# A change to a kernel

A Trainium2 kernel in raw Bass. Each change is traced through the code before it is run; then its result is given, and at the end why.

## The inputs

From the reference program:

~~~python
D_MODEL = 1024
BATCH = 1
SEQ = 1024
DEPTH = 1
DEC_BATCH = 8
DEC_SEQ = 8
PAST_LEN = 256
PAGE_SIZE = 128
N_META = 16
HEAD_DIM = 64
D_ATT = D_MODEL // 2
N_HEADS = D_ATT // HEAD_DIM
D_SSM = D_MODEL // 4
SSM_GROUP = 16
N_SSM_GROUPS = D_SSM // SSM_GROUP
SSM_STATE = 64
D_POOL = D_MODEL // 4
POOL_WINDOWS = (2, 4, 8, 16)
POOL_GROUP = D_POOL // len(POOL_WINDOWS)
POOL_BUF = max(POOL_WINDOWS) - 1
D_IN = 3 * D_ATT + N_HEADS + D_SSM + D_POOL
Q_BLOCK = 128
SCALE = HEAD_DIM ** -0.5
N_EXPERTS = 16
N_EXPERT_GROUPS = 4
EXPERTS_PER_GROUP = N_EXPERTS // N_EXPERT_GROUPS
TOP_K = 2
D_EXPERT = D_MODEL // 4
ALPHA = (2 * DEPTH) ** 0.25
BETA = (8 * DEPTH) ** -0.25
LN_EPS = 1e-5
NEG_INF = -1e30
DT_MIN = 1e-3
DT_MAX = 1e-1
kernel_name = 'hybrid_fox_s5_pool_moe_step'
~~~

The reference program's inputs, by name, type and shape:

~~~text
x_prompt: float32 [1, 1024, 1024]
x_sample: float32 [8, 8, 1024]
cache_k: float32 [20, 1, 128, 8, 64]
cache_v: float32 [20, 1, 128, 8, 64]
cache_logf: float32 [20, 1, 128, 8]
page_table: int32 [8, 2]
state_ssm_re: float32 [8, 1, 16, 64]
state_ssm_im: float32 [8, 1, 16, 64]
state_pool: float32 [8, 1, 15, 256]
meta_tokens: float32 [16, 1024]
ln0_g: float32 [1024]
ln0_b: float32 [1024]
w_in: float32 [1, 1024, 2056]
b_forget: float32 [1, 8]
ssm_lam_re: float32 [1, 16, 64]
ssm_lam_im: float32 [1, 16, 64]
ssm_log_dt: float32 [1, 16]
ssm_b_re: float32 [1, 16, 64, 16]
ssm_b_im: float32 [1, 16, 64, 16]
ssm_c_re: float32 [1, 16, 16, 64]
ssm_c_im: float32 [1, 16, 16, 64]
ssm_d: float32 [1, 256]
w_glu: float32 [1, 256, 256]
b_glu: float32 [1, 256]
w_pool: float32 [1, 4, 64, 64]
s_pool: float32 [1, 256]
w_out: float32 [1, 1024, 1024]
ln1_g: float32 [1, 1024]
ln1_b: float32 [1, 1024]
w_router: float32 [1024, 16]
b_router: float32 [16]
w_gate: float32 [1, 16, 1024, 256]
w_up: float32 [1, 16, 1024, 256]
w_down: float32 [1, 16, 256, 1024]
ln2_g: float32 [1, 1024]
ln2_b: float32 [1, 1024]
~~~

## The kernel

This version passes the check below. Parts that the changes do not touch are left out, as marked.

~~~python
import math
from contextlib import ExitStack, contextmanager
import concourse.bass as bass
from concourse import mybir
F32 = mybir.dt.float32
I32 = mybir.dt.int32
ALU = mybir.AluOpType
ACT = mybir.ActivationFunctionType
AX = mybir.AxisListType.X
P = 128
D = 1024
KD = D // P
# ... lines 13 to 16 left out
TOK = NPR + NSA
NT = (TOK + P - 1) // P
# ... lines 19 to 21 left out
DS = DPL = D // 4
# ... lines 23 to 34 left out
E, EG, DE = 16, 4, 256
MAIN, REM = 128, 32
CAP = MAIN + REM
NOV = 2 * TOK // (CAP + 1)
# ... lines 39 to 45 left out
class Link:
    def __init__(self, eng, sem):
        self.eng, self.sem, self.n = eng, sem, 0
    def __call__(self, ins):
        self.n += 1
        ins.then_inc(self.sem, 1)
        self.eng.wait_ge(self.sem, self.n)
# ... lines 53 to 62 left out
def hybrid_step(nc, A, O):
    ctx = ExitStack()
    with ctx:
# ... lines 66 to 80 left out
        bank = [duo[i // 2][:, 512 * (i % 2):512 * (i % 2) + 512] for i in range(8)]
# ... lines 82 to 88 left out
        gb = sb("gb", [P, 2, D])
# ... lines 90 to 94 left out
        arena = sb("arena", [P, AR])
        x_park = nc.dram_tensor("x_park", (NT, P, D), F32).ap()
        gate_sums = nc.dram_tensor("gate_sums", (2, H, TP), F32).ap()
        x_slots = nc.dram_tensor("x_slots", (E * CAP + 2 * TP, D), F32).ap()
        y_park = nc.dram_tensor("y_park", (E * CAP + 2 * TP + 2 * P, D), F32).ap()
# ... lines 100 to 143 left out
        with phase() as (mem, block):
# ... lines 145 to 147 left out
            xin = ([mixT[:, :, :].rearrange("p k t -> p (k t)")[:, D * s:D * (s + 1)] for s in range(4)]
                   + [U4_flat[:, D * s:D * (s + 1)] for s in range(2)])
# ... lines 150 to 269 left out
            def _(pool):
# ... lines 271 to 275 left out
                pool.sem_inc(s_ids, 1)
# ... lines 277 to 367 left out
            def _(act):
                S = nc.scalar
                chain = Link(act, s_a)
                def centre(t):
                    s = t % XSL
                    act.wait_ge(s_var, t + 1)
                    S.activation(st[s][:, 15:16], st[s][:, 14:15], ACT.Sqrt).then_inc(s_std, 1)
                    act.wait_ge(s_nb, t + 1)
                    S.activation(xin[s], xin[s], ACT.Identity, bias=st[s][:, 17:18],
                                 scale=st[s][:, 16:17]).then_inc(s_cen, 1)
                def copy_out(t):
                    for half in range(2):
                        act.wait_ge(s_turned, 2 * t + half + 1)
                        S.copy(xT[:, 4 * half:4 * half + 4, t * P:(t + 1) * P],
                               bank[half][:, :].rearrange("p (k t) -> p k t", k=4)).then_inc(s_copied, 1)
                def take(c, u):
# ... lines 384 to 387 left out
                    if u < 2:
                        S.copy(uT[:, m, c0:c0 + cn], src[:, 0:cn]).then_inc(s_free, 1)
                        return
                    pn = min(cn, NPR - c0)
                    ins = S.copy(line[:, m, PBUF + c0:PBUF + c0 + pn], src[:, 0:pn])
                    if c0 + cn > NPR:
                        ins = S.copy(
# ... lines 395 to 397 left out
                for t in range(NT):
                    centre(t)
                    if t == 1:
                        act.wait_ge(s_x, 1)
                        chain(S.activation(par[:, DT, :], par[:, LDT, :], ACT.Exp))
                    if t == 3:
                        act.wait_ge(s_x, 3)
                        chain(S.activation(par[:, MAG:MAG + 2, :], par[:, LRDT:LRDT + 2, :], ACT.Exp))
                        chain(S.activation(par[:, COS:COS + 2, :], par[:, ANG:ANG + 2, :], ACT.Sin))
# ... lines 407 to 419 left out
                chain(S.activation(soft[:, :, :], lfT[:, :, :], ACT.Abs))
                chain(S.activation(soft[:, :, :], soft[:, :, :], ACT.Exp, scale=-1.0))
                chain(S.activation(soft[:, :, :], soft[:, :, :], ACT.Ln, bias=1.0))
# ... lines 423 to 425 left out
            def _(dve):
# ... lines 427 to 451 left out
                def cmul(outr, outi, ar, ai, br, bi, t0, t1):
                    V.tensor_tensor(t0, ar, br, ALU.mult)
                    chain(V.tensor_tensor(t1, ai, bi, ALU.mult))
                    chain(V.tensor_tensor(outr, t0, t1, ALU.subtract))
# ... lines 456 to 475 left out
                def angles():
# ... lines 477 to 483 left out
                    chain(V.tensor_scalar(p_(KT, 2), p_(KT, 2), ROUND, None, ALU.subtract))
# ... lines 485 to 501 left out
                def input_gain():
# ... lines 503 to 512 left out
                    chain(V.tensor_tensor(p_(GI), p_(T0), p_(T1), ALU.subtract))
# ... lines 514 to 523 left out
                def block_matrices():
                    dve.wait_ge(s_pm, 4)
                    for (powers, nk, base, dst, sign_im) in ((wback, L, Bbar, Wbd, 1), (pw, L + 1, Craw, CA, -1)):
# ... lines 527 to 532 left out
                        for r in range(2):
# ... lines 534 to 537 left out
                            for g in range(2):
                                sl = slice(64 * g, 64 * g + 64)
                                out = dst[:, r, :, :].rearrange("p q (k n) -> p q k n", k=nk)
                                ins = V.tensor_tensor(out[sl, :, :, 16 * g:16 * g + 16], pr[0][sl], pr[1][sl],
                                                      ALU.add if r == 1 and sign_im > 0 else ALU.subtract)
# ... lines 543 to 591 left out
                V.scalar_tensor_tensor(lfT[:, :, :], lfT[:, :, :], 0.0, soft[:, :, :], ALU.min,
                                       ALU.subtract).then_inc(s_lf, 1)
# ... lines 594 to 609 left out
        with phase() as (mem, block):
# ... lines 611 to 614 left out
            s_tb = sem("s_T_built")
# ... lines 616 to 655 left out
            def _(pe):
# ... lines 657 to 676 left out
                last.then_inc(s_tb, 1)
# ... lines 678 to 712 left out
            def _(act):
                for b in range(4):
                    act.wait_ge(s_wt, b + 1)
                    nc.scalar.copy(WT[:, 2 * b:2 * b + 2, :, :].rearrange("p q r n -> p (q r n)"),
                                   bank[b][:, :]).then_inc(s_wc, 1)
                for n in range(2 * NPAIR):
                    act.wait_ge(s_in, n + 1)
                    nc.scalar.copy(Sin[:, n % 2, n // 2, :], bank[n % 4][:, 0:CH]).then_inc(s_ic, 1)
                def values(t):
                    act.wait_ge(s_vm, t + 1)
                    nc.scalar.copy(v_tok[:, t, :], bank[t % 4][:, :]).then_inc(s_vc, 1)
# ... lines 724 to 735 left out
            def _(dve):
                V = nc.vector
                chain = Link(dve, s_v)
                dve.wait_ge(s_tb, 1)
# ... lines 740 to 760 left out
                for h, xin_, xout in ((0, xq, [Xi[r][:, :, :, 1] for r in range(2)]),
                                      (1, [Xi[r][:, :, :, 1] for r in range(2)], fq)):
                    for r in range(2):
                        V.tensor_tensor(t_[0], A4[0], xin_[r], ALU.mult)
                        chain(V.tensor_tensor(t_[1], A4[1], xin_[1 - r], ALU.mult))
                        chain(V.tensor_tensor(t_[0], t_[0], t_[1], ALU.subtract if r == 0 else ALU.add))
# ... lines 767 to 775 left out
                chain(turn(S_, Xn, (ALU.add, ALU.subtract)))
# ... lines 777 to 783 left out
                turn(Xn, S_, (ALU.subtract, ALU.add)).then_inc(s_xs, 1)
# ... lines 785 to 791 left out
        with phase() as (mem, block):
# ... lines 793 to 903 left out
            def _(dve):
# ... lines 905 to 923 left out
                def average(m, half, sums, w):
                    r = slice(64 * half, 64 * half + 64)
                    chain(V.tensor_tensor(sums[r, PBUF:2 * PBUF], sums[r, PBUF:2 * PBUF], fix[r, m, :], ALU.mult))
                    V.scalar_tensor_tensor(pooled[r, m, 0:NPR], sums[r, PBUF:PBUF + NPR], 1.0 / w,
                                           line[r, m, PBUF:PBUF + NPR], ALU.mult, ALU.subtract)
                    def new(x):
                        return x.rearrange("p (b r) -> p b r", b=BS)[:, :, PBUF:PBUF + TS]
                    return V.scalar_tensor_tensor(
                        pooled[r, m, NPR:TOK].rearrange("p (b r) -> p b r", b=BS), new(sums[r, PBUF + NPR:LINE]),
                        1.0 / w, new(line[r, m, PBUF + NPR:LINE]), ALU.mult, ALU.subtract)
# ... lines 934 to 954 left out
        W_O_AT = AR - KD * D
        w_oh = [arena[:, W_O_AT + KD * 512 * (1 - n):W_O_AT + KD * 512 * (2 - n)].rearrange("p (k n) -> p k n", k=KD)
                for n in range(2)]
        with phase() as (mem, block):
# ... lines 959 to 1086 left out
            def _(sp):
# ... lines 1088 to 1099 left out
                for n, (dst, r0, span) in enumerate(((x_slots, 0, E * CAP // 2), (x_slots, E * CAP // 2, E * CAP // 2),
                                                     (y_park, E * CAP, TP), (y_park, E * CAP + TP, TP + 2 * P))):
                    for r in range(r0, r0 + span, 4 * P):
                        nr = min(4 * P, r0 + span - r)
                        sp.dma_start(dst[r:r + nr, :].rearrange("(p a) d -> p (a d)", p=P),
                                     fill[:, 0:nr * D // P]).then_inc(s_fill[n % 2], 16)
# ... lines 1106 to 1233 left out
            def copy_turned(eng, copy, h, i, t, bl, u, n):
                q = nq(t)
                eng.wait_ge(s_T[h], n)
                if t == NT - 1:
                    copy(pt[u % 2][h][:, 0:(len(bl) - 1) * q], bank[4 + h][:, 0:(len(bl) - 1) * q])
                    w = NPR - bl[-1] * P
                    last = copy(pt[u % 2][h][0:w, (len(bl) - 1) * q:len(bl) * q],
                                bank[4 + h][0:w, (len(bl) - 1) * q:len(bl) * q])
                else:
                    last = copy(pt[u % 2][h][:, 0:len(bl) * q], bank[4 + h][:, 0:len(bl) * q])
                last.then_inc(s_cp[h], 1)
            @block.scalar
            def _(act):
                S = nc.scalar
                taken = [0]
                def exps(i, t, h):
# ... lines 1250 to 1254 left out
                    S.activation(row, row, ACT.Exp, bias=mx[0:q, 2 * t + h, len(parts(t)) - 1:len(parts(t))], scale=-1.0,
                                 accum_out=lsum[0:q, 2 * t + h:2 * t + h + 1]).then_inc(s_ex, 1)
                def keys(i):
                    for g in (0, 2):
# ... lines 1259 to 1263 left out
                        if g == 0:
                            last = S.copy(k_tok[:, 0:4, :], bank[4][:, :].rearrange("p (t n) -> p t n", t=4))
                        else:
                            last = S.copy(k_tok[0:META + NSA, 8, :], bank[4][0:META + NSA, 0:P])
                        last.then_inc(s_cp[0], 1)
                def inverses(i, grp):
# ... lines 1270 to 1275 left out
                    S.copy(inv[:, 0:w], bank[4][:, 0:w]).then_inc(s_cp[0], 1)
                def turned_block(i, t, bl, u):
                    taken[0] += 1
                    copy_turned(act, S.copy, 0, i, t, bl, u, taken[0])
# ... lines 1280 to 1412 left out
        ov_tab = sb("ov_tab", [1, NOV], I32)
        ov_n = sb("ov_n", [1, 1], I32)
        ov_e = sb("ov_e", [P, NOV])
        ov_cur = sb("ov_cur", [P, 1])
        ov_idx = sb("ov_idx", [P, 2], I32)
        slotf = sb("slotf", [P, NT, 2])
        ov_of = sb("ov_of", [P, NT, 2])
        ov_t = sb("ov_t", [P, 2])
        dump = sb("dump", [P, 2])
        with phase() as (mem, block):
# ... lines 1423 to 1464 left out
            def small(*shape):
                n = math.prod(shape)
                ap = arena[:, cursor[0]:cursor[0] + n]
                cursor[0] += n
                if len(shape) == 1:
# ... lines 1470 to 1476 stand in the diff
            aff, biased, both = (small(NT, E) for _ in range(3))
            masked = biased
            sel = small(NT * 2, E).rearrange("p (t c) e -> p t c e", c=2)
            scr = small(NT * 2, E).rearrange("p (t c) e -> p t c e", c=2)
# ... lines 1481 to 1486 left out
            pref4, pref16, cap16, end16, e16, nth = small(NG4), small(E), small(E), small(E), small(E), small(NOV)
            tokrow, away = small(NT, 2), small(NT, 2)
            cnt, nov, upto_ = small(E), small(E), small(E)
            hot = small(NOV, E)
# ... lines 1491 to 1499 left out
            xg = [arena[:, at + D * n:at + D * (n + 1)] for n in range(2)]
            xr = arena[:, at + 2 * D:at + 3 * D]
            ys = [arena[:, at + D * (3 + n):at + D * (4 + n)] for n in range(2)]
            yr = arena[:, at + 5 * D:at + 6 * D]
            sil = [arena[:, at + 6 * D + 2 * CAP * n:at + 6 * D + 2 * CAP * (n + 1)] for n in range(2)]
            assert at + 6 * D + 4 * CAP <= AR
            mall = mixT[:, :, :].rearrange("p k t -> p (k t)")
            xall = mall[:, 0:5 * KD * CAP].rearrange("p (s k n) -> p s k n", s=5, k=KD)
            at = 5 * KD * CAP
            hid = [mall[:, at + 2 * CAP * n:at + 2 * CAP * (n + 1)].rearrange("p (j n) -> p j n", j=2) for n in range(6)]
# ... lines 1510 to 1512 left out
            h_all = xT[:, :, :].rearrange("p k t -> p (k t)").rearrange("p (t d) -> p t d", d=D)
            SLOTS = 8
            ya = [arena[:, D * s:D * (s + 1)] for s in range(SLOTS)]
            yb = [arena[:, D * (SLOTS + s):D * (SLOTS + s + 1)] for s in range(SLOTS)]
# ... lines 1517 to 1551 left out
            s_v = sem("c_vector_chain")
# ... lines 1553 to 1561 left out
            s_lc = sem("c_logits_taken")
# ... lines 1563 to 1566 left out
            s_sl = sem("t_slots")
            s_sct = sem("t_rows_scattered")
            s_tb = sem("t_overflow_table")
            s_oi = sem("o_index_ready")
            s_oq = sem("o_index_chain")
            s_of = sem("o_output_taken")
            s_ox = sem("o_rows_turned")
            s_oc = sem("o_rows_copied")
            s_ow = sem("o_weights")
            s_ogu = sem("o_gate_up")
            s_os = sem("o_silu")
            s_oh = sem("o_hidden")
            s_od = sem("o_down")
            s_oA = sem("o_output_low")
            s_oD = sem("o_output_high")
# ... lines 1582 to 1599 left out
            s_yo = [sem(f"e_output_stored{n}") for n in range(2)]
# ... lines 1601 to 1610 left out
            s_nb2 = sem("f_bias")
            s_cen2 = sem("f_centred")
            s_gn2 = sem("f_gained")
            s_y = sem("f_output_ready")
            s_o = [sem(f"f_output_stored{s}") for s in range(SLOTS)]
# ... lines 1616 to 1624 stand in the diff
                sp.dma_start(ptab[:, :], A["page_table"].rearrange("(a b) j -> a (b j)", a=1)).then_inc(s_tab, 16)
                sp.dma_start(w_oh[1], A["w_out"][0].rearrange("(k p) n -> p k n", p=P)[:, :, 512:D]).then_inc(s_wob, 16)
                def load_x(t):
                    sp.dma_start(h_all[:, t, :], x_park[t]).then_inc(s_x[t % 3], 16)
                def load_past(b):
# ... lines 1630 to 1635 left out
                    for j in range(NPAGE):
                        page = sp.value_load(ptab[0:1, b * NPAGE + j:b * NPAGE + j + 1], min_val=0, max_val=NPOOL - 1)
                        for key, src, dst in (("l", cl, lc), ("k", ck, kc), ("v", cv, vc)):
                            sp.dma_start(dst[s][:, j, :], src[bass.ds(page, 1), :, :].rearrange("a p n -> p (a n)")
# ... lines 1640 to 1642 left out
                def load_gate(e):
                    if e >= 2:
                        sp.wait_ge(s_gt, e - 1)
                    sp.dma_start(w_gu[e % 2][:, 0:DW], gate_src[e]).then_inc(s_gw[e % 2], 16)
                def load_up(e):
                    if e >= 2:
                        sp.wait_ge(s_up, e - 1)
                    sp.dma_start(w_gu[e % 2][:, DW:2 * DW], up_src[e]).then_inc(s_uw[e % 2], 16)
                def load_down(e):
                    if e >= 5:
                        sp.wait_ge(s_dn, out_no(4 * ((e - 5) // 4) + 3) + 2)
                    sp.dma_start(w_dn[e % 5].rearrange("p (j d) -> p j d", j=2), down_src[e]).then_inc(s_dw[e % 5], 16)
                def load_rows(e):
                    if e >= 2:
                        sp.wait_ge(s_xt, 2 * turn_no(e - 2) + 2)
                    sp.dma_start(xg[e % 2], x_slots[e * CAP:e * CAP + MAIN, :]).then_inc(s_xg[e % 2], 16)
                def load_rest(g):
                    if g >= 1:
                        sp.wait_ge(s_xt, 2 * (5 * (g - 1)) + 2)
                    for n in range(4):
                        at = (4 * g + n) * CAP + MAIN
                        sp.dma_start(xr[REM * n:REM * (n + 1), :], x_slots[at:at + REM, :]).then_inc(s_xr, 16)
                def store(e):
                    sp.wait_ge(s_yA, out_no(e) + 1)
                    sp.wait_ge(s_yD, out_no(e) + 1)
                    sp.dma_start(y_park[e * CAP:e * CAP + MAIN, :], ys[e % 2]).then_inc(s_yo[e % 2], 16)
                def store_rest(g):
                    sp.wait_ge(s_yA, out_no(4 * g + 3) + 2)
                    sp.wait_ge(s_yD, out_no(4 * g + 3) + 2)
                    for n in range(4):
                        at = (4 * g + n) * CAP + MAIN
                        sp.dma_start(y_park[at:at + REM, :], yr[REM * n:REM * (n + 1), :]).then_inc(s_yr, 16)
# ... lines 1675 to 1684 left out
                load_gate(0)
                load_up(0)
# ... lines 1687 to 1693 left out
                load_gate(1)
                load_up(1)
                load_down(0)
                load_down(1)
                sp.wait_ge(s_h, NT)
                sp.dma_start(gb[:, 0, :], bcast_rows(A["ln2_g"][0], P)).then_inc(s_g2[0], 16)
                sp.dma_start(gb[:, 1, :], bcast_rows(A["ln2_b"][0], P)).then_inc(s_g2[1], 16)
                sp.wait_ge(s_sct, 16 * 2 * NT)
                load_rest(0)
# ... lines 1703 to 1708 stand in the diff
                    sp.sem_inc(s_hold, 1)
                    sp.dma_start(w_dn[2], gate_src[bass.ds(e, 1), :, :].rearrange("a p n -> p (a n)")).then_inc(s_ow, 16)
                    sp.dma_start(w_dn[3], up_src[bass.ds(e, 1), :, :].rearrange("a p n -> p (a n)")).then_inc(s_ow, 16)
                    sp.dma_start(w_dn[4].rearrange("p (j d) -> p j d", j=2),
                                 down_src[bass.ds(e, 1), :, :, :].rearrange("a p j d -> p (a j) d")).then_inc(s_ow, 16)
                def done(n):
# ... lines 1715 to 1741 stand in the diff
                    sp.wait_ge(s_y, t + 1)
                    if t == 0:
                        sp.dma_start(yp[0:P - META, :], h_all[META:P, t, :]).then_inc(s_o[s], 16)
                    elif t < NT - 1:
# ... lines 1746 to 1753 left out
            def _(pe):
# ... lines 1755 to 1779 left out
                def route(t):
                    pe.wait_ge(s_hc, 2 * t + 2)
                    if t >= 1:
                        pe.wait_ge(s_lc, t)
# ... lines 1784 to 1790 stand in the diff
                    last.then_inc(s_lg, 1)
# ... lines 1792 to 1798 stand in the diff
                    T.matmul(bank[B_LG][:, TOT:TOT + w], all1, flat, start=True, stop=True).then_inc(s_rk, 1)
                def turn_past(b):
                    s, use = b % 2, b // 2 + 1
                    for j in range(NPAGE):
# ... lines 1803 to 1850 left out
                def waited():
                    pe.sem_inc(s_holdp, 1)
                def body(i):
                    pe.wait_ge(s_ow, i * 48 + 48)
                    waited()
                    for t in range(NT):
                        n = i * NT + t
                        for half in range(2):
                            for k in range(4):
                                last = T.transpose(bank[4 + half][:, k * P:(k + 1) * P],
                                                   h_all[:, t, 4 * half + k::KD], ident[:, :])
                        last.then_inc(s_ox, 1)
                        pe.wait_ge(s_oc, n * 2 + 2)
                        waited()
                        for which in range(2):
                            for j in range(2):
                                for k in range(KD):
                                    last = T.matmul(bank[which][:, P * j:P * (j + 1)],
                                                    w_dn[2 + which][:, k * DE + j * P:k * DE + (j + 1) * P],
                                                    xall[:, 4, k, 0:P], start=(k == 0), stop=(k == KD - 1))
                        last.then_inc(s_ogu, 1)
                        pe.wait_ge(s_oh, n + 1)
                        pe.wait_ge(s_oA, n + 1)
                        pe.wait_ge(s_oD, n + 1)
                        waited()
                        for half in range(2):
                            for j in range(2):
                                last = T.matmul(bank[6 + half], hid[5][:, j, 0:P],
                                                w_dn[4][:, j * D + 512 * half:j * D + 512 * half + 512],
                                                start=(j == 0), stop=(j == 1))
                        last.then_inc(s_od, 1)
# ... lines 1882 to 1888 left out
                def gate_or_up(e, which):
                    for j in range(2):
                        for k in range(KD):
                            last = T.matmul(bank[2 * (e % 2) + which][:, CAP * j:CAP * (j + 1)],
                                            w_gu[e % 2][:, DW * which + k * DE + j * P:DW * which + k * DE + (j + 1) * P],
                                            xall[:, e % 5, k, :], start=(k == 0), stop=(k == KD - 1))
                    return last
                def down(e):
# ... lines 1897 to 1901 left out
                    for half in range(2):
                        for j in range(2):
                            last = T.matmul(bank[6 + half], hid[e % 6][:, j, 0:MAIN],
                                            w_dn[e % 5][:, j * D + 512 * half:j * D + 512 * half + 512],
                                            start=(j == 0), stop=(j == 1))
                    last.then_inc(s_dn, 1)
                def down_rest(g):
                    pe.wait_ge(s_yA, out_no(4 * g + 3) + 1)
                    pe.wait_ge(s_yD, out_no(4 * g + 3) + 1)
                    for half in range(2):
                        for j in range(2):
                            for n in range(4):
                                e = 4 * g + n
                                last = T.matmul(bank[6 + half][REM * n:REM * (n + 1), :], hid[e % 6][:, j, MAIN:CAP],
                                                w_dn[e % 5][:, j * D + 512 * half:j * D + 512 * half + 512],
# ... lines 1917 to 1919 left out
                for t in range(NT):
# ... lines 1921 to 1936 left out
                    if t == 5:
                        pe.wait_ge(s_pc, 11)
                        ranks(0)
                    if t < BS:
# ... lines 1941 to 1956 stand in the diff
                turn_rows(1, xg[0])
                for e in range(E):
                    pe.wait_ge(s_gw[e % 2], 16 * (e // 2 + 1))
                    pe.wait_ge(s_xc, 2 * turn_no(e) + 2)
# ... lines 1961 to 1973 left out
                        turn_rows(turn_no(e + 1), xg[(e + 1) % 2])
                    if e >= 1:
                        down(e - 1)
                down(E - 1)
# ... lines 1978 to 1983 stand in the diff
                    pe.wait_ge(s_dg, 2 * t + 2)
                    pe.wait_ge(s_ya[s], 16 * (t // SLOTS + 1))
                    pe.wait_ge(s_yb[s], 16 * (t // SLOTS + 1))
                    if t >= 4:
# ... lines 1988 to 1995 left out
            def _(act):
                S = nc.scalar
                def centre(t):
                    s = t % 3
                    act.wait_ge(s_var, t + 1)
                    S.activation(ln[s][:, 15:16], ln[s][:, 14:15], ACT.Sqrt).then_inc(s_std, 1)
                    act.wait_ge(s_nb, t + 1)
                    S.activation(h_all[:, t, :], h_all[:, t, :], ACT.Identity, bias=ln[s][:, 17:18],
                                 scale=ln[s][:, 16:17]).then_inc(s_cen, 1)
                def h_turned(t):
                    if t >= 2:
                        act.wait_ge(s_lg, t - 1)
                    for half in range(2):
                        act.wait_ge(s_ht, 2 * t + half + 1)
                        S.copy(hT[t % 2][:, 4 * half:4 * half + 4, :],
                               bank[B_HT + half].rearrange("p (k n) -> p k n", k=4)).then_inc(s_hc, 1)
                def take_logits(t):
                    act.wait_ge(s_lg, t + 1)
                    S.activation(el[:, t, :], bank[B_LG][:, 0:E], ACT.Exp, scale=-1.0).then_inc(s_lc, 1)
                def keys(b):
                    if b >= 1:
                        act.wait_ge(s_sc, b)
                    for c in range(2):
                        act.wait_ge(s_kt, b * 2 + (c + 1))
                        S.copy(kT[:, 2 * c:2 * c + 2, 0:PAST],
                               bank[B_K[c]][:, :].rearrange("p (a n) -> p a n", a=2)).then_inc(s_kc, 1)
                for t in range(NT + 1):
                    if t >= 1:
                        centre(t - 1)
                    if t < BS:
                        keys(t)
                        act.wait_ge(s_mx, t + 1)
                        S.activation(pr_[0:64, :], bank[B_SC][0:64, 0:NK], ACT.Exp, bias=st[0:64, 0, 0:1],
                                     accum_out=st[0:64, 1, 0:1]).then_inc(s_ex, 1)
                    if t >= 1:
                        h_turned(t - 1)
                    if t < BS:
                        act.wait_ge(s_tt, t + 1)
                        S.copy(pT[:, 0:128], bank[B_PT][:, 0:128])
# ... lines 2035 to 2054 stand in the diff
                        S.copy(xall[:, e % 5, 4 * half:4 * half + 4, 0:MAIN],
                               bank[4 + half].rearrange("p (k n) -> p k n", k=4)).then_inc(s_xc, 1)
                def copy_rest(g):
                    for half in range(2):
                        act.wait_ge(s_xt, 2 * 5 * g + half + 1)
                        src = bank[4 + half].rearrange("p (k n) -> p k n", k=4)
                        for n in range(4):
                            last = S.copy(xall[:, (4 * g + n) % 5, 4 * half:4 * half + 4, MAIN:CAP],
                                          src[:, :, REM * n:REM * (n + 1)])
                        last.then_inc(s_xc, 1)
                def low(no, dst):
                    act.wait_ge(s_dn, no + 1)
                    S.copy(dst[:, 0:512], bank[6]).then_inc(s_yA, 1)
                copy_rest(0)
                copy_rows(0)
                for e in range(E):
# ... lines 2071 to 2073 left out
                    S.activation(sil[e % 2], bank[2 * (e % 2)][:, 0:2 * CAP], ACT.Silu).then_inc(s_si, 1)
# ... lines 2075 to 2083 left out
                    if e >= 1:
                        if e >= 3:
                            act.wait_ge(s_yo[(e - 1) % 2], 16 * ((e - 1) // 2))
                        low(out_no(e - 1), ys[(e - 1) % 2])
                act.wait_ge(s_yo[(E - 1) % 2], 16 * ((E - 1) // 2))
# ... lines 2089 to 2094 stand in the diff
                for u in range(NT):
                    s = u % SLOTS
                    rows = slice(0, min(P, TOK - u * P))
                    act.wait_ge(s_var2, u + 1)
                    S.activation(st2[s][rows, 15:16], st2[s][rows, 14:15], ACT.Sqrt).then_inc(s_std2, 1)
                    act.wait_ge(s_nb2, u + 1)
                    S.activation(h_all[rows, u, :], h_all[rows, u, :], ACT.Identity, bias=st2[s][rows, 17:18],
                                 scale=st2[s][rows, 16:17]).then_inc(s_cen2, 1)
            @block.gpsimd
            def _(pool):
# ... lines 2105 to 2118 left out
                chain(G.iota(nth, [[1, NOV]], base=1, channel_multiplier=0, **imp))
                chain(G.iota(tokrow, [[2 * P, NT], [1, 2]], base=E * CAP, channel_multiplier=2, **imp))
                chain(G.iota(dump[:, :], [[1, 2]], base=E * CAP + 2 * TP, channel_multiplier=2, **imp))
                def scatter(b):
                    pool.wait_ge(s_sl, b + 1)
                    for t in range(*BATCH[b]):
                        rows = min(P, TOK - t * P)
                        for c in range(2):
                            G.indirect_dma_start(
                                out=x_slots, out_offset=bass.IndirectOffsetOnAxis(ap=slot_i[0:rows, t, c:c + 1], axis=0),
                                in_=h_all[0:rows, t, :], in_offset=None).then_inc(s_sct, 16)
                pool.wait_ge(s_gb[1], 16)
                for t in range(NT):
                    pool.wait_ge(s_gn, t + 1)
                    G.tensor_tensor(h_all[:, t, :], h_all[:, t, :], gb[:, 1, :], ALU.add).then_inc(s_h, 1)
                    if t == 5:
# ... lines 2135 to 2140 stand in the diff
                        n = i * NT + t
                        pool.wait_ge(s_oA, n + 2)
                        pool.sem_inc(s_holdg, 1)
                        pool.wait_ge(s_oD, n + 2)
                        pool.sem_inc(s_holdg, 1)
                        pool.wait_ge(s_oi, n + 1)
                        pool.sem_inc(s_holdg, 1)
                        for c in range(2):
                            G.indirect_dma_start(out=y_park,
                                                 out_offset=bass.IndirectOffsetOnAxis(ap=ov_idx[:, c:c + 1], axis=0),
                                                 in_=ys[0], in_offset=None).then_inc(s_oy, 16)
                        pool.wait_ge(s_oy, n * 32 + 32)
                        pool.sem_inc(s_of, 1)
                overflow(pool, lambda: pool.sem_inc(s_of, 1), body, lambda n: None)
                def gather(t):
# ... lines 2156 to 2159 left out
                    for c, (dst, sm_) in enumerate(((ya, s_ya), (yb, s_yb))):
                        G.indirect_dma_start(out=dst[s][0:rows, :], out_offset=None, in_=y_park,
                                             in_offset=bass.IndirectOffsetOnAxis(ap=slot_i[0:rows, t, c:c + 1], axis=0)
                                             ).then_inc(sm_[s], 16)
                for n in range(2):
                    pool.wait_ge(s_yo[n], 16 * E // 2)
# ... lines 2166 to 2176 left out
            def _(dve):
# ... lines 2178 to 2236 left out
                def choose(b):
                    t0, t1 = BATCH[b]
                    n = t1 - t0
                    ts = slice(t0, t1)
                    dve.wait_ge(s_lc, t1)
                    chain(V.tensor_scalar(aff[:, ts, :], el[:, ts, :], 1.0, None, ALU.add))
                    chain(V.reciprocal(aff[:, ts, :], aff[:, ts, :]))
                    tt(biased[:, ts, :], aff[:, ts, :], outer(br[:, :], n), ALU.add)
                    b4 = biased[:, ts, :].rearrange("p t (g e) -> p (t g) e", e=EG)
                    pq = pairs[:, 0:n * NG4, :]
                    V.tensor_tensor(pq[:, :, 0:3], b4[:, :, 0:3], b4[:, :, 1:4], ALU.add)
                    V.tensor_tensor(pq[:, :, 3:5], b4[:, :, 0:2], b4[:, :, 2:4], ALU.add)
                    tt(pq[:, :, 5:6], b4[:, :, 0:1], b4[:, :, 3:4], ALU.add)
                    gs, k4, bs = gscore[:, 0:n, :], key4[:, 0:n, :], best[:, 0:n]
                    chain(V.tensor_reduce(gs.rearrange("p t g -> p (t g)"), pq, AX, ALU.max))
                    chain(V.tensor_reduce(bs, gs, AX, ALU.max))
                    tt(k4, gs, inner(bs, NG4), ALU.is_ge)
                    tt(k4, k4, outer(pref4, n), ALU.mult)
                    chain(V.tensor_reduce(bs, k4, AX, ALU.max))
                    tt(k4, k4, inner(bs, NG4), ALU.is_equal)
                    g4 = k4.rearrange("p t g -> p (t g)")
                    mk, sc = masked[:, ts, :], scr[:, ts, 0, :]
                    m4 = mk.rearrange("p t (g e) -> p (t g) e", e=EG)
                    tt(m4, b4, inner(g4, EG), ALU.mult)
                    chain(V.tensor_scalar(k4, k4, -NEG, NEG, ALU.mult, ALU.add))
                    tt(m4, m4, inner(g4, EG), ALU.add)
                    for c in range(2):
                        pick = sel[:, ts, c, :]
                        chain(V.tensor_reduce(bs, mk, AX, ALU.max))
                        tt(pick, mk, inner(bs, E), ALU.is_ge)
                        tt(pick, pick, outer(pref16, n), ALU.mult)
                        chain(V.tensor_reduce(bs, pick, AX, ALU.max))
                        tt(pick, pick, inner(bs, E), ALU.is_equal)
                        if c == 0:
                            chain(V.scalar_tensor_tensor(mk, pick, 3 * NEG, mk, ALU.mult, ALU.add))
                    tt(both[:, ts, :], sel[:, ts, 0, :], sel[:, ts, 1, :], ALU.add)
                    V.tensor_tensor(both[:, ts, :], both[:, ts, :], inner(valid[:, ts], E), ALU.mult).then_inc(s_both, 1)
                    tt(scr[:, ts, :, :], sel[:, ts, :, :], aff[:, ts, :].unsqueeze(2).to_broadcast([P, n, 2, E]), ALU.mult)
                    chain(V.tensor_reduce(wsel[:, ts, :], scr[:, ts, :, :], AX, ALU.add))
                    tt(wsum[:, ts], wsel[:, ts, 0], wsel[:, ts, 1], ALU.add)
                    chain(V.reciprocal(wsum[:, ts], wsum[:, ts]))
                    tt(wsel[:, ts, :], wsel[:, ts, :], inner(wsum[:, ts], 2), ALU.mult)
                def slots(b):
                    t0, t1 = BATCH[b]
                    n = t1 - t0
                    ts = slice(t0, t1)
                    dve.wait_ge(s_rk, b + 1)
                    for t in range(t0, t1):
                        at = TOT + (t - t0) * E
                        tt(prior[:, t + 1, :], prior[:, t, :], bank[B_LG][:, at:at + E], ALU.add)
                    tt(rank[:, ts, :], prior[:, ts, :],
                       bank[B_LG][:, RK:RK + n * E].rearrange("p (t e) -> p t e", e=E), ALU.add)
                    tt(past[:, ts, :], rank[:, ts, :], outer(end16, n), ALU.is_ge)
                    chain(V.scalar_tensor_tensor(rank[:, ts, :], past[:, ts, :], BIG, rank[:, ts, :], ALU.mult, ALU.add))
                    tt(scr[:, ts, :, :], sel[:, ts, :, :], rank[:, ts, :].unsqueeze(2).to_broadcast([P, n, 2, E]), ALU.mult)
                    chain(V.tensor_reduce(slotf[:, ts, :], scr[:, ts, :, :], AX, ALU.add))
                    tt(away[:, ts, :], tokrow[:, ts, :], slotf[:, ts, :], ALU.subtract)
                    chain(V.scalar_tensor_tensor(away[:, ts, :], slotf[:, ts, :], BIG, away[:, ts, :], ALU.is_ge, ALU.mult))
                    tt(slotf[:, ts, :], slotf[:, ts, :], away[:, ts, :], ALU.add)
                    V.tensor_copy(slot_i[:, ts, :], slotf[:, ts, :]).then_inc(s_sl, 1)
                def overflow_table():
                    tt(cnt, prior[:, NT, :], cap16, ALU.subtract)
                    chain(V.tensor_scalar(nov, cnt, float(CAP), None, ALU.is_gt))
                    chain(V.tensor_tensor_scan(upto_, all1[:, 0:E], nov, 0.0, ALU.mult, ALU.add))
                    tt(hot, outer(upto_, NOV), inner(nth, E), ALU.is_equal)
                    tt(cnt, nov, e16, ALU.mult)
                    tt(hot, hot, outer(cnt, NOV), ALU.mult)
                    chain(V.tensor_reduce(ov_e[:, :], hot, AX, ALU.add))
                    tt(scr, sel, e16.unsqueeze(1).unsqueeze(1).to_broadcast([P, NT, 2, E]), ALU.mult)
                    chain(V.tensor_reduce(ov_of[:, :, :], scr, AX, ALU.add))
                    chain(V.scalar_tensor_tensor(ov_of[:, :, :], slotf[:, :, :], float(E * CAP), ov_of[:, :, :],
                                                 ALU.is_ge, ALU.mult))
                    V.tensor_scalar(ov_tab[:, :], ov_e[0:1, :], -1.0, 0.0, ALU.add, ALU.max)
                    V.tensor_copy(ov_n[:, :], upto_[0:1, E - 1:E]).then_inc(s_tb, 1)
# ... lines 2311 to 2321 left out
                for t in range(NT):
# ... lines 2323 to 2329 left out
                    if t == 4:
                        choose(0)
                    if t == 5:
                        slots(0)
                    if t == 7:
                        choose(1)
                    if t == 8:
                        slots(1)
# ... lines 2338 to 2367 stand in the diff
                for e in range(E):
                    if e >= 5 and e % 4 == 1:
                        g = (e - 5) // 4
                        if g >= 1:
# ... lines 2372 to 2377 left out
                    V.tensor_tensor(hid[e % 6].rearrange("p j n -> p (j n)"), sil[e % 2],
                                    bank[2 * (e % 2) + 1][:, 0:2 * CAP], ALU.mult).then_inc(s_hid, 1)
                    if e >= 1:
                        if e >= 3:
                            dve.wait_ge(s_yo[(e - 1) % 2], 16 * ((e - 1) // 2))
                        high(out_no(e - 1), ys[(e - 1) % 2])
                dve.wait_ge(s_yo[(E - 1) % 2], 16 * ((E - 1) // 2))
# ... lines 2385 to 2390 stand in the diff
                    dve.wait_ge(s_cen2, t + 1)
                    V.tensor_tensor(h_all[rows, t, :], h_all[rows, t, :], gb[rows, 0, :], ALU.mult).then_inc(s_gn2, 1)
                dve.wait_ge(s_g2[0], 16)
                for t in range(NT):
# ... lines 2395 to 2415 left out
_OUTS = [("y_prompt", (1, SEQ, D)), ("y_sample", (BS, TS, D)),
# ... lines 2417 to 2435 left out
~~~

## The check

Each version is built for the chip and then run in the instruction-level simulator with its race detector on. The run must end, and the outputs must be finite and agree with the reference within bounds. A version can fail by a data race, a semaphore race, a deadlock, NaN or inf, wrong values, a read of memory that it has not written, or a refusal by the build. The simulator fills memory that was never written with NaN and refuses most reads of bytes that still belong to an earlier tile.

## Change 1, to the kernel above

~~~diff
--- before.py
+++ after.py
@@ -1470,7 +1470,7 @@
                     return ap
                 return ap.rearrange("p (a b) -> p a b", b=shape[1])
             NG4 = E // EG
-            BATCH = ((0, 4), (4, 7), (7, 9))
+            BATCH = ((0, 4), (4, 7), (7, 8), (8, 9))
             before = small(P)
             all1 = small(P)
             valid = small(NT)
@@ -1616,9 +1616,11 @@
             def overflow(eng, prologue, body, epilogue):
                 n = eng.value_load(ov_n[0:1, 0:1], min_val=0, max_val=NOV)
                 prologue()
-                with eng.Fori(0, NOV) as i:
-                    with eng.If(i < n):
-                        body(i)
+                with eng.Fori(0, 1) as any_:
+                    with eng.If(any_ < n):
+                        with eng.Fori(0, NOV) as i:
+                            with eng.If(i < n):
+                                body(i)
                 epilogue(n)
             @block.sync
             def _(sp):
@@ -1703,6 +1705,28 @@
                 load_rows(0)
                 load_rows(1)
                 sp.wait_ge(s_tb, 1)
+                load_down(2)
+                load_down(3)
+                load_down(4)
+                for e in range(E):
+                    if e % 4 == 0 and e // 4 + 1 < E // 4:
+                        load_rest(e // 4 + 1)
+                    if e >= 1 and e + 1 < E:
+                        load_rows(e + 1)
+                    if e + 2 < E:
+                        load_gate(e + 2)
+                    if e >= 5 and e % 4 == 1:
+                        store_rest((e - 5) // 4)
+                    for n in range(5, E):
+                        if (n - 5) // 4 * 4 + 5 + (n - 5) % 4 // 2 == e:
+                            load_down(n)
+                    if e + 2 < E:
+                        load_up(e + 2)
+                    if e >= 1:
+                        store(e - 1)
+                store(E - 1)
+                store_rest(E // 4 - 1)
+                sp.wait_ge(s_tb, 1)
                 def body(i):
                     e = sp.value_load(ov_tab[0:1, bass.ds(i, 1)], min_val=0, max_val=E - 1)
                     sp.wait_ge(s_od, i * NT + 1)
@@ -1715,27 +1739,6 @@
                     sp.wait_ge(s_od, n * NT + 1)
                     sp.sem_inc(s_hold, 1)
                 overflow(sp, lambda: None, body, done)
-                load_down(2)
-                load_down(3)
-                load_down(4)
-                for e in range(E):
-                    if e + 2 < E:
-                        load_gate(e + 2)
-                    if e >= 5 and e % 4 == 1:
-                        store_rest((e - 5) // 4)
-                    for n in range(5, E):
-                        if (n - 5) // 4 * 4 + 5 + (n - 5) % 4 // 2 == e:
-                            load_down(n)
-                    if e + 2 < E:
-                        load_up(e + 2)
-                    if e % 4 == 3 and e + 1 < E:
-                        load_rest(e // 4 + 1) if e // 4 + 1 < E // 4 else None
-                    if e + 2 < E:
-                        load_rows(e + 2)
-                    if e >= 1:
-                        store(e - 1)
-                store(E - 1)
-                store_rest(E // 4 - 1)
                 yp = O["y_prompt"][0]
                 for t in range(NT):
                     s = t % SLOTS
@@ -1784,7 +1787,7 @@
                     if t == 5:
                         pe.wait_ge(s_sl, 1)
                     if t == 8:
-                        pe.wait_ge(s_sl, 2)
+                        pe.wait_ge(s_sl, 3)
                     for k in range(KD):
                         last = T.matmul(bank[B_LG][:, 0:E], hT[t % 2][:, k, :], w_r[:, k, :],
                                         start=(k == 0), stop=(k == KD - 1))
@@ -1792,7 +1795,7 @@
                 def ranks(b):
                     t0, t1 = BATCH[b]
                     w = (t1 - t0) * E
-                    pe.wait_ge(s_lc, (5, 8, 9)[b])
+                    pe.wait_ge(s_lc, (5, 8, 8, 9)[b])
                     pe.wait_ge(s_both, b + 1)
                     flat = both[:, t0:t1, :].rearrange("p t e -> p (t e)")
                     T.matmul(bank[B_LG][:, RK:RK + w], before, flat, start=True, stop=True)
@@ -1941,16 +1944,9 @@
                         weigh(t)
                 ranks(1)
                 turn(NT - 1)
+                ranks(2)
                 route(NT - 1)
-                ranks(2)
-                def released():
-                    pe.sem_inc(s_od, 1)
-                pe.wait_ge(s_tb, 1)
-                def done(n):
-                    pe.wait_ge(s_oA, n * NT + 1)
-                    pe.wait_ge(s_oD, n * NT + 1)
-                    waited()
-                overflow(pe, released, body, done)
+                ranks(3)
                 pe.wait_ge(s_xr, 64)
                 turn_rows(0, xr)
                 pe.wait_ge(s_xg[0], 16)
@@ -1978,6 +1974,14 @@
                 down_rest(E // 4 - 1)
                 pe.wait_ge(s_yA, out_no(E - 1) + 2)
                 pe.wait_ge(s_yD, out_no(E - 1) + 2)
+                def released():
+                    pe.sem_inc(s_od, 1)
+                pe.wait_ge(s_tb, 1)
+                def done(n):
+                    pe.wait_ge(s_oA, n * NT + 1)
+                    pe.wait_ge(s_oD, n * NT + 1)
+                    waited()
+                overflow(pe, released, body, done)
                 for t in range(NT):
                     s, b = t % SLOTS, t % 4
                     rows = slice(0, min(P, TOK - t * P))
@@ -2035,20 +2039,6 @@
                         S.copy(pT[0:TS, 128:192], bank[B_PT][0:TS, 128:192]).then_inc(s_tc, 1)
                     if t >= 1:
                         take_logits(t - 1)
-                def body(i):
-                    for t in range(NT):
-                        n = i * NT + t
-                        act.wait_ge(s_ox, n + 1)
-                        for half in range(2):
-                            S.copy(xall[:, 4, 4 * half:4 * half + 4, 0:P],
-                                   bank[4 + half].rearrange("p (k n) -> p k n", k=4)).then_inc(s_oc, 1)
-                        act.wait_ge(s_ogu, n + 1)
-                        S.activation(sil[1][:, 0:2 * P], bank[0][:, 0:2 * P], ACT.Silu).then_inc(s_os, 1)
-                        act.wait_ge(s_od, n + 2)
-                        act.wait_ge(s_of, n + 1)
-                        S.copy(ys[0][:, 0:512], bank[6]).then_inc(s_oA, 1)
-                act.wait_ge(s_tb, 1)
-                overflow(act, lambda: act.sem_inc(s_oA, 1), body, lambda n: act.wait_ge(s_of, n * NT + 1))
                 def copy_rows(e):
                     for half in range(2):
                         act.wait_ge(s_xt, 2 * turn_no(e) + half + 1)
@@ -2089,6 +2079,21 @@
                 low(out_no(E - 1), ys[(E - 1) % 2])
                 act.wait_ge(s_yr, 64 * (E // 4 - 1))
                 low(out_no(E - 1) + 1, yr)
+                def body(i):
+                    for t in range(NT):
+                        n = i * NT + t
+                        act.wait_ge(s_ox, n + 1)
+                        for half in range(2):
+                            S.copy(xall[:, 4, 4 * half:4 * half + 4, 0:P],
+                                   bank[4 + half].rearrange("p (k n) -> p k n", k=4)).then_inc(s_oc, 1)
+                        act.wait_ge(s_ogu, n + 1)
+                        S.activation(sil[1][:, 0:2 * P], bank[0][:, 0:2 * P], ACT.Silu).then_inc(s_os, 1)
+                        act.wait_ge(s_od, n + 2)
+                        act.wait_ge(s_of, n + 1)
+                        S.copy(ys[0][:, 0:512], bank[6]).then_inc(s_oA, 1)
+                act.wait_ge(s_tb, 1)
+                act.wait_ge(s_yo[0], 16 * E // 2)
+                overflow(act, lambda: act.sem_inc(s_oA, 1), body, lambda n: act.wait_ge(s_of, n * NT + 1))
                 for t in range(NT):
                     for c in range(2):
                         S.activation(dg[t][c], ident[:, :], ACT.Copy, scale=wsel[:, t, c:c + 1]).then_inc(s_dg, 1)
@@ -2135,6 +2140,7 @@
                         scatter(0)
                 scatter(1)
                 scatter(2)
+                scatter(3)
                 pool.wait_ge(s_tb, 1)
                 def body(i):
                     for t in range(NT):
@@ -2338,30 +2344,9 @@
                 normalise(NT - 1)
                 choose(2)
                 slots(2)
+                choose(3)
+                slots(3)
                 overflow_table()
-                def body(i):
-                    for t in range(NT):
-                        n = i * NT + t
-                        V.tensor_copy(ov_cur[:, :], ov_e[:, bass.ds(i, 1)]).then_inc(s_oq, 1)
-                        dve.wait_ge(s_oq, n * 5 + 1)
-                        V.tensor_tensor(ov_t[:, :], slotf[:, t, :], dump[:, :], ALU.subtract).then_inc(s_oq, 1)
-                        dve.wait_ge(s_oq, n * 5 + 2)
-                        V.scalar_tensor_tensor(ov_t[:, :], ov_of[:, t, :], ov_cur[:, 0:1], ov_t[:, :],
-                                               ALU.is_equal, ALU.mult).then_inc(s_oq, 1)
-                        dve.wait_ge(s_oq, n * 5 + 3)
-                        V.tensor_tensor(ov_t[:, :], ov_t[:, :], dump[:, :], ALU.add).then_inc(s_oq, 1)
-                        dve.wait_ge(s_oq, n * 5 + 4)
-                        dve.wait_ge(s_of, n + 1)
-                        V.tensor_copy(ov_idx[:, :], ov_t[:, :]).then_inc(s_oi, 1)
-                        dve.wait_ge(s_oi, n + 1)
-                        dve.wait_ge(s_os, n + 1)
-                        V.tensor_tensor(hid[5][:, :, 0:P], sil[1][:, 0:2 * P].rearrange("p (j n) -> p j n", j=2),
-                                        bank[1][:, 0:2 * P].rearrange("p (j n) -> p j n", j=2), ALU.mult).then_inc(s_oh, 1)
-                        dve.wait_ge(s_od, n + 2)
-                        V.tensor_copy(ys[0][:, 512:D], bank[7]).then_inc(s_oD, 1)
-                        dve.sem_inc(s_oq, 1)
-                dve.wait_ge(s_tb, 1)
-                overflow(dve, lambda: dve.sem_inc(s_oD, 1), body, lambda n: dve.wait_ge(s_of, n * NT + 1))
                 def high(no, dst):
                     dve.wait_ge(s_dn, no + 1)
                     V.tensor_copy(dst[:, 512:D], bank[7]).then_inc(s_yD, 1)
@@ -2385,6 +2370,30 @@
                 high(out_no(E - 1), ys[(E - 1) % 2])
                 dve.wait_ge(s_yr, 64 * (E // 4 - 1))
                 high(out_no(E - 1) + 1, yr)
+                def body(i):
+                    for t in range(NT):
+                        n = i * NT + t
+                        V.tensor_copy(ov_cur[:, :], ov_e[:, bass.ds(i, 1)]).then_inc(s_oq, 1)
+                        dve.wait_ge(s_oq, n * 5 + 1)
+                        V.tensor_tensor(ov_t[:, :], slotf[:, t, :], dump[:, :], ALU.subtract).then_inc(s_oq, 1)
+                        dve.wait_ge(s_oq, n * 5 + 2)
+                        V.scalar_tensor_tensor(ov_t[:, :], ov_of[:, t, :], ov_cur[:, 0:1], ov_t[:, :],
+                                               ALU.is_equal, ALU.mult).then_inc(s_oq, 1)
+                        dve.wait_ge(s_oq, n * 5 + 3)
+                        V.tensor_tensor(ov_t[:, :], ov_t[:, :], dump[:, :], ALU.add).then_inc(s_oq, 1)
+                        dve.wait_ge(s_oq, n * 5 + 4)
+                        dve.wait_ge(s_of, n + 1)
+                        V.tensor_copy(ov_idx[:, :], ov_t[:, :]).then_inc(s_oi, 1)
+                        dve.wait_ge(s_oi, n + 1)
+                        dve.wait_ge(s_os, n + 1)
+                        V.tensor_tensor(hid[5][:, :, 0:P], sil[1][:, 0:2 * P].rearrange("p (j n) -> p j n", j=2),
+                                        bank[1][:, 0:2 * P].rearrange("p (j n) -> p j n", j=2), ALU.mult).then_inc(s_oh, 1)
+                        dve.wait_ge(s_od, n + 2)
+                        V.tensor_copy(ys[0][:, 512:D], bank[7]).then_inc(s_oD, 1)
+                        dve.sem_inc(s_oq, 1)
+                dve.wait_ge(s_tb, 1)
+                dve.wait_ge(s_yo[0], 16 * E // 2)
+                overflow(dve, lambda: dve.sem_inc(s_oD, 1), body, lambda n: dve.wait_ge(s_of, n * NT + 1))
                 chain2 = Link(dve, s_v2)
                 def gain(t):
                     rows = slice(0, min(P, TOK - t * P))
~~~

### Trace

1. Hunks in order.
- `BATCH` goes from three to four batches, `(7, 8), (8, 9)`.
- `overflow` gains an outer `Fori(0, 1)` and `If(any_ < n)`.
- SP: the expert loads and stores move ahead of `overflow`, with a second `s_tb` wait. `load_rest` and `load_rows` move to the head of the trip, and the index changes to `load_rows(e + 1)`.
- PE: `route(8)` waits `s_sl` 3. `ranks` takes `(5, 8, 8, 9)[b]`. `ranks(2)` precedes `route(8)`, `ranks(3)` follows it, and the overflow block moves after `down_rest`.
- ACT: the overflow block moves after the last `low`, with a new wait on `s_yo[0]`.
- Pool: `scatter(3)` is added.
- DVE: `choose(3)` and `slots(3)` are added, and the overflow block moves as on ACT.

2. Batch counts. TOK is 16 + 1024 + 64 = 1104, so NT = 9. Batches 2 and 3 hold tile 7 and tile 8. `choose` raises `s_both`, `ranks` raises `s_rk` and `slots` raises `s_sl`, once per batch, so each ends at 4. `slots(2)` writes `prior[:, 8]` and `slots(3)` writes `prior[:, 9]`; `overflow_table` reads `prior[:, NT]`, which is `prior[:, 9]`. `scatter` still issues 2 DMAs for each of 9 tiles, so `s_sct` still reaches `16 * 2 * NT` = 288. A batch of one tile gives views such as [128, 1, 16] and [128, 1, 2, 16]; each rearrange merges a size-1 dim evenly. Closed.

3. Can `ranks(2)`, now before `route(8)`, overwrite the RK and TOT columns of `bank[B_LG]` while `slots(1)` reads them? It waits `s_both` 3, raised in `choose(2)`. DVE runs `slots(1)` at t == 8 of its loop, before `choose(2)`, and the reads go through `tt`. The last bank read feeds `rank`, then later work up to `slot_i`. The body of `tt` is not printed, but DVE is a strict FIFO queue by the Trainium skill's TensorE page, and dependent work follows those reads before `s_both` 3. ACT's read of tile 7's logits is covered by `s_lc` 8; routes 0 to 7 are the ones issued by then, which is why the constant is 8.

4. Can `route(8)` write columns 0:16 of that bank while `slots(2)` reads RK and TOT? The PSUM page says two engines on one bank and quadrant collide even at different columns, so a wait is needed. `pe.wait_ge(s_sl, 3)` provides it, since `slots(2)` raises `s_sl` to 3 in its final copy. `ranks(3)` waits `s_lc` 9, so ACT has taken tile 8's logits, and `s_both` 4, which follows `slots(2)`. Each matmul into the bank is a finished group with `start=True, stop=True` or a finished k chain, so clearing written-bits harms no open group.

5. Is there a cycle? `choose(2)` needs `s_lc` 8, from `take_logits(7)` in ACT's trip 8, which precedes its `centre(8)` trip. `normalise(8)` precedes it on DVE, with no printed dependency on `ranks(2)`. PE then issues `turn(8)` and `ranks(2)`; `slots(2)` runs, `s_sl` becomes 3 and `route(8)` goes. ACT's `h_turned(8)` needs `s_lg` 7 and `turn(8)`, both earlier. `take_logits(8)` gives `s_lc` 9, then `choose(3)`, `ranks(3)`, `slots(3)`. No cycle.

6. PE formerly waited `s_tb`, `s_oA` and `s_oD` before `turn_rows(0, xr)`. Are banks 4, 5 and 0 to 3 still free without them? PE now waits `s_xr` 64, whose loads follow `sp.wait_ge(s_sct, 288)`, hence `scatter(3)`, hence `s_sl` 4, hence all DVE reads of routing PSUM. ACT's last bank read is covered by `s_lc` 9. After `s_sl` 4 DVE runs only `overflow_table`, whose operands are SBUF names. Bank conflicts are closed.

7. ACT also loses its `s_tb` wait before `copy_rest(0)` and `sil`. Could these overwrite what `overflow_table` still reads? `xall` is in `mixT`, while `scr`, `hot` and `sel` come from `small`, in the arena. `sil` starts at `at + 6 * D`; `xg` starts at `at` and `xr` at `at + 2 * D`, and both were already loaded before `s_tb` in the old order. The computation of `at` is left out, so non-overlap of the small areas with `sil` and `ys` is not proved by a printed line; no printed line shows an overlap.

8. SP: `load_down(2..4)` formerly followed `s_od` 1, raised by PE after its own `s_tb` wait. Now they follow SP's `s_tb` wait. `s_tb` follows `slots(3)`, which needs `ranks(3)`, PE's last routing work. That is as late for PE's reads as before.

9. SP loop by hand.
- Trip 0: `load_rest(1)` waits `s_xt` 2, the transposes of `xr`; `load_gate(2)` waits `s_gt` 1.
- Trip 1: `load_rows(2)` waits `2 * turn_no(0) + 2`. From `load_rest` (turn 5g for rests), expert turns are 1 to 4, 6 to 9 and so on, so the wait is 4. `store(0)` then waits for `down(0)`, in PE trip 1, which needs rows 2 just loaded.
- Trip 4: `load_rest(2)` waits `s_xt` 12, that is turns 0 to 5. Turn 5 comes before expert 4's turn in PE trip 3, and its rows were loaded in trip 0. `load_rows(5)` waits 10.
- Trip 8: `load_rest(3)` waits 22, turn 10, before expert 8's turn in PE trip 7; its rows came in trip 4.
- Trip 12: `e // 4 + 1` is 4, so nothing. Trip 14 loads rows 15; trip 15 skips.
All 16 rows and four rests are loaded once. `load_rows(e + 1)` sits before `store(e - 1)` in the trip, so PE trip e's turn of expert e + 1 never waits behind its own `down(e - 1)`. No deadlock.

10. Moved overflow, buffers. PE's `released` runs after the final `s_yA` and `s_yD` waits, so `w_dn[2..4]` (experts 12, 13, 14) are finished with; SP's loads wait `s_od` `i * NT + 1`, at least 1. `xall` slot 4 was expert 14's; ACT rewrites it after `s_ox`, later than PE's use. `hid[5]` was expert 11's, and `sil[1]` expert 15's, read by DVE before `down(15)`. Banks 6 and 7 were evacuated by those same waits.

11. `ys[0]` was expert 14's, possibly still being stored. ACT and DVE both wait `s_yo[0]` at `16 * E // 2` = 128. Even experts 0 to 14 are eight stores of 16, so 128 is the total and no partial sum can meet it. The transposes read `h_all`, which is rewritten only in the final section, after each engine's overflow and, for the gathered rows, after Pool.

12. Waits with n = 0. Each engine still runs its prologue: `s_od` 1, `s_oA` 1, `s_oD` 1, `s_of` 1. The epilogues ask for 1 each: SP `s_od`, PE `s_oA` and `s_oD`, ACT and DVE `s_of`. Pool reaches its prologue early and independently. With n = 1, nine tiles raise `s_od` to 10, and `n * NT + 1` = 10. Closed.

13. Nested control flow. `any_` is 0, so the outer test is 0 < n; the inner loop and body are the old ones, with `i` still the inner index and all engines branching on the same `ov_n`. `ov_n` is written before `s_tb`, and every engine waits `s_tb` before its load. Whether the builder objects to the nesting has no printed line; the nested `If` inside `Fori` was already used.

14. Pool's gathers into `ya` and `yb` overlay the expert buffers. Pool leaves the body only after `s_oy` for the last scatter, which follows `s_oA` and `s_oD`, hence the last overflow reads and writes. It then waits both `s_yo` as before.

15. Weighing: no fault found. The riskiest new access is `ranks(2)` into `bank[B_LG]` before `route(8)`, closed by `pe.wait_ge(s_both, b + 1)` and `pe.wait_ge(s_sl, 3)`; next is `ys[0]`, closed by the new `s_yo[0]` wait. The remaining doubt is the unprinted arena layout and the nested loop. The forecast is a pass.

Verdict before the run: it passes the check (chance of passing: 82 in 100).

### Result

The version passed the check. It also gave the right result on a Trainium2 chip.

## Why change 1 passed

A near version failed with a data race:

~~~text
RaceCondition: Single-core race (core 0)
WRITE(arena) without proper synchronization with prior op READ(arena) which is DVE instruction #1210, but this WRITE is only synchronized with DVE instructions through #1209. The current op is SDMA packets on HWDGE queue of SP (qSPDynamicHW) engines 0,1,2,3,4,5,6,7,8,9,10,11,12,13,14,15 (#187 on engine 0).
Prior Instruction I-9493 : DVE TensorTensor out=[dt.float32@arena_set+12457:[[21120, 128], [1, 16]]] in=[dt.float32@arena_set+11991:[[21120, 128], [1, 16]], dt.float32@arena_set+12360:[[21120, 128], [1, 16]]] op=AluOpType.subtract  update:S[c_vector_chain]++1
[cut]
~~~

From that version to this one:

~~~diff
--- before.py
+++ after.py
@@ -1705,4 +1705,5 @@
                 load_rows(0)
                 load_rows(1)
+                sp.wait_ge(s_tb, 1)
                 load_down(2)
                 load_down(3)
~~~

The easiest place to break was SP's early `load_down(3)` and `load_down(4)`. Before the change these loads stood behind both `sp.wait_ge(s_tb, 1)` and the overflow block's `sp.wait_ge(s_od, n * NT + 1)`. Now the first `s_tb` wait alone separates them from `overflow_table`.

Without it, the last bar is `sp.wait_ge(s_sct, 16 * 2 * NT)`. That rests on the scatters and so on `slots(3)`'s copy into `slot_i`, which fits "only synchronized with DVE instructions through #1209". The next DVE instruction, #1210, is the subtract `tt(cnt, prior[:, NT, :], cap16, ALU.subtract)`. The offsets confirm this: from `cap16` at 12360, three areas of 16, `nth` of 2208 // 161 = 13 and two of 18 reach 12457, which is `cnt`.

`load_rest(0)`, `load_rows(0)` and `load_rows(1)` precede the wait in both versions, so the racing write is likely one of the newly exposed loads. The message does not name it, and the definition of `w_dn` is left out.

The deciding rule comes from the message and the code: within a phase, an SP DMA that reuses arena bytes needs a wait covering the last compute reader. `s_tb` is raised by the final copy of `overflow_table`, so it covers them all. The passing kernel has the same wait.

The trace in hindsight. The forecast was right. Step 8 came closest to the decisive line: it noted that the loads follow SP's `s_tb` wait, but tested only "PE's reads" and missed the table's DVE reads of the arena. Step 7 asked about that reuse for ACT's writes alone and left it open on the unprinted `at`.

Step 6 is false in "After `s_sl` 4 DVE runs only `overflow_table`": the expert loop follows and reads `bank[2 * (e % 2) + 1]`, behind expert semaphores, so no harm came of it.

The other counts hold on recounting: 288, 12, 22, 128, 10. Steps 3, 7 and 13 leaned on left-out lines or unknown builder behaviour. The run settles the nested-loop build and, for the simulator, the overlaps.

To carry over. When DMA loads are moved ahead of a block in a kernel that reuses one arena, check which wait still orders them after the last compute reader of those bytes. A semaphore raised before the final table computation does not cover its reads.
